# A change to a kernel

A Trainium2 kernel in Tile for eight cores. Each change is traced through the code before it is run; then its result is given, and at the end why.

## The inputs

From the reference program:

~~~python
D_MODEL = 1024
BATCH = 1
SEQ = 256
DEPTH = 2
CHUNK = 64
WINDOW = 128
WIN_CHUNKS = WINDOW // CHUNK
BAND = (WIN_CHUNKS + 1) * CHUNK
HEAD_DIM = 64
ATTN_WIDTH = D_MODEL // 2
N_Q_HEADS = ATTN_WIDTH // HEAD_DIM
N_KV_HEADS = N_Q_HEADS // 4
KV_WIDTH = N_KV_HEADS * HEAD_DIM
LRU_WIDTH = D_MODEL
LRU_BLOCKS = 16
LRU_BLOCK = LRU_WIDTH // LRU_BLOCKS
CONV_WIDTH = 4
LRU_C = 8.0
N_MEM = 256
MEM_HEADS = 4
MEM_WIDTH = D_MODEL // 2
MEM_HEAD_DIM = MEM_WIDTH // MEM_HEADS
N_BRANCH = 3
D_FF = 11 * D_MODEL // 4
EPS = 1e-6
IN_WIDTH = ATTN_WIDTH + 2 * KV_WIDTH + 2 * LRU_WIDTH + MEM_WIDTH + N_BRANCH * D_MODEL
kernel_name = 'hybrid_swa_rglru_memory_macaron'
~~~

The reference program's inputs, by name, type and shape, before any split over the cores:

~~~text
x: bfloat16 [1, 256, 1024]
mem: bfloat16 [1, 256, 1024]
ffn1_norm: bfloat16 [2, 1024]
ffn1_w_gate: bfloat16 [2, 1024, 2816]
ffn1_w_up: bfloat16 [2, 1024, 2816]
ffn1_w_down: bfloat16 [2, 2816, 1024]
mix_norm: bfloat16 [2, 1024]
w_in: bfloat16 [2, 1024, 6400]
gate_bias: bfloat16 [2, 3072]
attn_sinks: bfloat16 [2, 8]
w_attn_out: bfloat16 [2, 512, 1024]
conv_w: bfloat16 [2, 4, 1024]
conv_b: bfloat16 [2, 1024]
lru_wa: bfloat16 [2, 16, 64, 64]
lru_ba: bfloat16 [2, 1024]
lru_wx: bfloat16 [2, 16, 64, 64]
lru_bx: bfloat16 [2, 1024]
lru_lambda: bfloat16 [2, 1024]
w_lru_out: bfloat16 [2, 1024, 1024]
mem_norm: bfloat16 [2, 1024]
w_mem_kv: bfloat16 [2, 1024, 1024]
w_mem_out: bfloat16 [2, 512, 1024]
w_out: bfloat16 [2, 1024, 1024]
ffn2_norm: bfloat16 [2, 1024]
ffn2_w_gate: bfloat16 [2, 1024, 2816]
ffn2_w_up: bfloat16 [2, 1024, 2816]
ffn2_w_down: bfloat16 [2, 2816, 1024]
final_norm: bfloat16 [1024]
~~~

## The kernel

This version passes the check below.

~~~python
import numpy as np
import concourse.bass as bass
from concourse import mybir
BF = mybir.dt.bfloat16
F16 = mybir.dt.float16
F32 = mybir.dt.float32
I32 = mybir.dt.int32
ALU = mybir.AluOpType
ACTF = mybir.ActivationFunctionType
AX = mybir.AxisListType
CORES = ("core_a", "core_b", "hbm")
G8 = [list(range(8))]
DEPTH = 2
EPS = 1e-6
XR, YR, QK, CQ, VV, GG, WIN = 0, 128, 256, 384, 512, 576, 960
def input_shard_spec():
    return {
        "ffn1_w_gate": (None, None, CORES),
        "ffn1_w_up": (None, None, CORES),
        "ffn1_w_down": (None, CORES, None),
        "ffn2_w_gate": (None, None, CORES),
        "ffn2_w_up": (None, None, CORES),
        "ffn2_w_down": (None, CORES, None),
        "mix_norm": (None, CORES),
        "ffn2_norm": (None, CORES),
        "final_norm": (CORES,),
        "attn_sinks": (None, CORES),
        "w_attn_out": (None, None, CORES),
        "conv_w": (None, None, CORES),
        "conv_b": (None, CORES),
        "lru_wa": (None, CORES, None, None),
        "lru_ba": (None, CORES),
        "lru_wx": (None, CORES, None, None),
        "lru_bx": (None, CORES),
        "lru_lambda": (None, CORES),
        "w_lru_out": (None, None, CORES),
        "w_mem_out": (None, None, CORES),
        "w_out": (None, None, CORES),
    }
def _bias_table():
    q = np.arange(256)
    k = np.arange(256)
    dist = np.abs(q[:, None] - k[None, :]).astype(np.float32)
    dc = q[:, None] // 64 - k[None, :] // 64
    ok = (dc >= 0) & (dc <= 2)
    tab = np.zeros((8, 128, 384), np.float32)
    for h in range(8):
        b = np.where(ok, np.float32(2.0 ** (-(h + 1))) * dist, np.float32(1e30))
        tab[h, :, 0:128] = b[0:128, 0:128]
        tab[h, :, 128:384] = b[128:256, :]
    return tab
def kernel(tc, ins, outs):
    nc = tc.nc
    V, S, PE, GP, SY = nc.vector, nc.scalar, nc.tensor, nc.gpsimd, nc.sync
    NB = 2 * (10 * DEPTH)
    pid = nc.sync.partition_id()
    pidg = nc.gpsimd.partition_id()
    bias_tab = nc.inline_tensor(_bias_table(), name="alibi_bias")
    ident_np = nc.inline_tensor(np.eye(128, dtype=np.float32), name="ident_f32")
    from contextlib import ExitStack
    es = ExitStack()
    with es:
        const = es.enter_context(tc.sbuf_pool(name="const", bufs=1))
        wp = es.enter_context(tc.sbuf_pool(name="wp", bufs=1))
        wf = es.enter_context(tc.sbuf_pool(name="wf", bufs=2))
        evp = es.enter_context(tc.sbuf_pool(name="evp", bufs=1))
        wk = es.enter_context(tc.sbuf_pool(name="wk", bufs=2))
        pp = es.enter_context(tc.psum_pool(name="pp", bufs=8))
        def ps(shape, dt=F32):
            return pp.tile(shape, dt, name="ps", tag="ps")
        bufs = {}
        for l in range(DEPTH):
            for t in range(2):
                for nm, shp in (("b1", [128, 8, 128]), ("a1", [128, 8, 128]), ("s1", [128, 8, 2]), ("c", [128, 8, 2, 128]),
                                ("d", [128, 8, 128]), ("e", [128, 8, 128]), ("f", [128, 8, 2]), ("b2", [128, 8, 128]),
                                ("a2", [128, 8, 128]), ("s2", [128, 8, 2])):
                    if l == 0:
                        bufs[nm, l, t] = evp.tile(shp, BF, name=f"rx_{nm}_{t}")
                    else:
                        bufs[nm, l, t] = bufs[nm, 0, t]
        cc = es.enter_context(tc.collective(replica_groups=G8, shared_outs=[b[:] for k, b in bufs.items() if k[1] == 0], sems=NB))
        sem_of = {k: i for i, k in enumerate(bufs)}
        def send(key, src, pattern, alltoall=False):
            dst = bufs[key]
            sem = cc.sems[sem_of[key]]
            kw = {"rearrange": pattern} if alltoall else {"repeat": pattern}
            inc = cc.remote_dma_broadcast_einops(dst[:], src, remote_sem=sem, **kw)
            cc.wait_inc(sem, inc, acquire=[dst[:]])
        chain = []
        DEPTHQ = 3
        SYNC = mybir.DependencyInfo(mybir.DependencyClass.Sync, mybir.DependencyReason.DATA)
        def wload(out, in_):
            i = SY.dma_start(out=out, in_=in_)
            if len(chain) >= DEPTHQ:
                tc.add_manual_dep(i.ins, chain[-DEPTHQ].ins.name, SYNC, reason="pace weight loads")
            chain.append(i)
        def rows(ap):
            return ap.rearrange("(k p) n -> p k n", p=128)
        W = {}
        def load_ffn(n, l):
            for nm in ("gate", "up"):
                src = rows(ins[f"ffn{n}_w_{nm}"][l])
                tl = wf.tile([128, 8, 352], BF, name=f"w{nm}", tag=f"w{nm}")
                for k in (0, 4):
                    wload(tl[:, k:k + 4, :], src[:, k:k + 4, :])
                W[nm, n, l] = tl
            tl = wf.tile([128, 3, 1024], BF, name="wdown", tag="wdown")
            src = ins[f"ffn{n}_w_down"][l]
            wload(tl[:, 0:2, :], src[0:256, :].rearrange("(k p) n -> p k n", p=128))
            wload(tl[0:96, 2, :], src[256:352, :])
            W["down", n, l] = tl
        def load_memkv(l):
            tl = wp.tile([128, 8, 192], BF, name=f"wmkv{l}")
            src = rows(ins["w_mem_kv"][l])
            wload(tl[:, :, 0:128], src[:, :, bass.ds(pid // 2 * 128, 128)])
            wload(tl[:, :, 128:192], src[:, :, bass.ds(pid * 64 + 512, 64)])
            W["mkv", l] = tl
        def load_win(l):
            tl = wp.tile([128, 8, WIN], BF, name=f"win{l}")
            src = rows(ins["w_in"][l])
            hm = pid // 2
            for dst, off, n in ((XR, pid * 128 + 768, 128), (QK, pid * 64, 64),
                                (QK + 64, pid // 4 * 64 + 512, 64), (CQ, hm * 128 + 2816, 128),
                                (YR, pid * 128 + 1792, 128), (VV, pid // 4 * 64 + 640, 64), (GG, pid * 128 + 3328, 128),
                                (GG + 128, pid * 128 + 4352, 128), (GG + 256, pid * 128 + 5376, 128)):
                if dst == GG:
                    load_memkv(l)
                wload(tl[:, :, dst:dst + n], src[:, :, bass.ds(off, n)])
            W["in", l] = tl
        def load_br(l):
            tl = wp.tile([128, 8, 128], BF, name=f"wam{l}")
            wload(tl[0:64], ins["w_attn_out"][l].rearrange("(r p) n -> p r n", p=64))
            wload(tl[64:128], ins["w_mem_out"][l].rearrange("(r p) n -> p r n", p=64))
            W["am", l] = tl
            tl = wp.tile([128, 8, 128], BF, name=f"wlru{l}")
            wload(tl[:], rows(ins["w_lru_out"][l]))
            W["lru", l] = tl
            tl = wp.tile([128, 8, 128], BF, name=f"wout{l}")
            wload(tl[:], rows(ins["w_out"][l]))
            W["out", l] = tl
        x_tok = wp.tile([128, 2, 1024], BF, name="x_tok", tag="k4", bufs=3)
        xin = ins["x"][0].rearrange("(t p) n -> p t n", p=128)
        SY.dma_start(out=x_tok[:, 0, :], in_=xin[:, 0, :])
        SY.dma_start(out=x_tok[:, 1, :], in_=xin[:, 1, :])
        x_own = const.tile([128, 2, 128], BF, name="x_own")
        SY.dma_start(out=x_own[:], in_=xin[:, :, bass.ds(pid * 128, 128)])
        identf = const.tile([128, 128], F32, name="identf")
        S.dma_start(out=identf[:], in_=ident_np[:, :])
        prow0 = const.tile([8, 128], BF, name="prow0")
        S.dma_start(out=prow0[:], in_=ins["ffn1_norm"][0].rearrange("(k p) -> k p", p=128))
        prow = const.tile([128, 128], BF, name="prow")
        V.memset(prow[:], 0.0)
        GP.dma_start(out=prow[8:10, :], in_=ins["mix_norm"][:, :])
        GP.dma_start(out=prow[10:12, :], in_=ins["ffn2_norm"][:, :])
        GP.dma_start(out=prow[12:13, :], in_=ins["ffn1_norm"][1:2, bass.ds(pidg * 128, 128)])
        GP.dma_start(out=prow[13:14, :], in_=ins["final_norm"][:].rearrange("(o p) -> o p", o=1))
        GP.dma_start(out=prow[14:22, :], in_=ins["conv_w"].rearrange("l j c -> (l j) c"))
        GP.dma_start(out=prow[22:24, :], in_=ins["conv_b"][:, :])
        GP.dma_start(out=prow[24:26, :], in_=ins["lru_ba"][:, :])
        GP.dma_start(out=prow[26:28, :], in_=ins["lru_bx"][:, :])
        GP.dma_start(out=prow[28:30, :], in_=ins["lru_lambda"][:, :])
        GP.dma_start(out=prow[30:36, :], in_=ins["gate_bias"].rearrange("l (b c) -> (l b) c", b=3)[:, bass.ds(pidg * 128, 128)])
        GP.dma_start(out=prow[36:52, :], in_=ins["mem_norm"].rearrange("l (k p) -> (l k) p", p=128))
        sink_row = const.tile([1, 2], BF, name="sink_row")
        GP.dma_start(out=sink_row[:], in_=ins["attn_sinks"].rearrange("l o -> o l"))
        abias = const.tile([128, 384], F32, name="abias")
        GP.dma_start(out=abias[:], in_=bias_tab[bass.ds(pidg, 1), :, :].rearrange("o p k -> (o p) k"))
        load_ffn(1, 0)
        mem_tok = wp.tile([128, 2, 1024], BF, name="mem_tok", tag="k4", bufs=3)
        wload(mem_tok[:], ins["mem"][0].rearrange("(t p) n -> p t n", p=128))
        load_win(0)
        load_br(0)
        load_ffn(2, 0)
        load_ffn(1, 1)
        load_win(1)
        load_br(1)
        load_ffn(2, 1)
        blk = {}
        for l in range(DEPTH):
            for nm in ("wa", "wx"):
                tl = const.tile([128, 128], BF, name=f"blk_{nm}{l}")
                V.memset(tl[:], 0.0)
                for j in range(2):
                    GP.dma_start(out=tl[64 * j:64 * j + 64, 64 * j:64 * j + 64], in_=ins[f"lru_{nm}"][l, j])
                blk[nm, l] = tl
        identb = const.tile([128, 128], BF, name="identb")
        V.tensor_copy(identb[:], identf[:])
        identh = const.tile([128, 128], F16, name="identh")
        V.tensor_copy(identh[:], identf[:])
        onesf = const.tile([128, 128], F32, name="onesf")
        V.memset(onesf[:], 1.0)
        onesb = const.tile([128, 1], BF, name="onesb")
        V.memset(onesb[:], 1.0)
        onesrow = const.tile([1, 128], BF, name="onesrow")
        V.memset(onesrow[:], 1.0)
        g_ffn1_0 = const.tile([128, 8], F32, name="g_ffn1_0")
        pt = ps([128, 8], BF)
        PE.transpose(pt[:, :], prow0[:], identb[0:8, 0:8])
        V.tensor_copy(g_ffn1_0[:], pt[:])
        par = const.tile([128, 52], F32, name="par")
        def pcol(i):
            return par[:, i:i + 1]
        nsink = const.tile([128, 2], F32, name="nsink")
        cdec = const.tile([128, 2], F32, name="cdec")
        hbias = const.tile([128, 12], F32, name="hbias")
        convd = {}
        def load_params():
            pt = ps([128, 128], BF)
            PE.transpose(pt[:, :], prow[:], identb[:])
            V.tensor_copy(par[:], pt[:, 0:52])
            V.tensor_scalar(hbias[:], par[:, 24:36], 0.5, None, ALU.mult)
            pt = ps([128, 2])
            PE.matmul(pt[:], onesrow[:], sink_row[:], start=True, stop=True)
            V.tensor_scalar(nsink[:], pt[:], -1.0, None, ALU.mult)
        def load_params2():
            nlam = const.tile([128, 2], F32, name="nlam")
            V.tensor_scalar(nlam[:], par[:, 28:30], -1.0, None, ALU.mult)
            absl = const.tile([128, 2], F32, name="absl")
            V.tensor_tensor(absl[:], par[:, 28:30], nlam[:], ALU.max)
            el = const.tile([128, 2], F32, name="el")
            S.activation(el[:], absl[:], ACTF.Exp, scale=-1.0)
            sp = const.tile([128, 2], F32, name="sp")
            S.activation(sp[:], el[:], ACTF.Ln, bias=1.0)
            V.scalar_tensor_tensor(sp[:], nlam[:], 0.0, sp[:], ALU.max, ALU.add)
            V.tensor_scalar(cdec[:], sp[:], -4.0, None, ALU.mult)
            for l in range(DEPTH):
                for j in range(4):
                    cd = const.tile([128, 128], BF, name=f"convd{l}{j}")
                    V.tensor_scalar(cd[:], identb[:], pcol(14 + 4 * l + j), None, ALU.mult)
                    convd[l, j] = cd
        K1, K2 = 0.703952253, 2.38924456
        RC = 0.5 * K1 ** 3 * 32.0
        def rsqrt(x):
            y = wk.tile([128, 1], I32, name="nr_y0")
            V.tensor_scalar(y[:], x[:].bitcast(I32), -0.5, float(0x5F1FFFF9), ALU.mult, ALU.add)
            y = y[:].bitcast(F32)
            t = wk.tile([128, 1], F32, name="nr_t")
            V.scalar_tensor_tensor(t[:], y, x[:], y, ALU.mult, ALU.mult)
            z = wk.tile([128, 1], F32, name="nr_z")
            V.scalar_tensor_tensor(z[:], t[:], -K2, y, ALU.add, ALU.mult)
            V.scalar_tensor_tensor(t[:], z[:], x[:], z[:], ALU.mult, ALU.mult)
            r = wk.tile([128, 1], F32, name="nr_r", bufs=4)
            V.scalar_tensor_tensor(r[:], t[:], -3.0 / K1 ** 2, z[:], ALU.add, ALU.mult)
            return r
        def tok_sumsq(src):
            junk = wk.tile([128, 1024], BF, name="tn_junk", tag="k2", bufs=4)
            ss = wk.tile([128, 1], F32, name="tn_ss")
            S.activation(junk[:], src, ACTF.Square, accum_out=ss[:])
            return ss
        def tok_norm(src, ss):
            V.tensor_scalar(ss[:], ss[:], 1024 * EPS, None, ALU.add)
            r = rsqrt(ss)
            xn = wk.tile([128, 1024], F16, name="tn_xn", tag="k2", bufs=4)
            V.tensor_scalar(xn[:], src, r[:], RC, ALU.mult, ALU.mult)
            return xn
        xres = [const.tile([128, 128], F32, name=f"xres{t}") for t in range(2)]
        h0 = [wk.tile([128, 8, 128], F16, name=f"h0_{t}", bufs=1) for t in range(2)]
        def prep_x(t, ss):
            xn = tok_norm(x_tok[:, t, :], ss)
            p = ps([128, 8, 128], F16)
            for k in range(8):
                PE.transpose(p[:, k, :], xn[:, 128 * k:128 * k + 128], identh[:])
            for k in range(8):
                if k % 2 == 0:
                    S.activation(h0[t][:, k, :], p[:, k, :], ACTF.Copy, scale=g_ffn1_0[:, k:k + 1])
                else:
                    V.tensor_scalar(h0[t][:, k, :], p[:, k, :], g_ffn1_0[:, k:k + 1], None, ALU.mult)
            p = ps([128, 128], BF)
            PE.transpose(p[:], x_own[:, t, :], identb[:])
            S.copy(xres[t][:], p[:])
        kmem, vmem = {}, {}
        def mem_norm_T():
            ss = [tok_sumsq(mem_tok[:, t, :]) for t in range(2)]
            mT = wp.tile([128, 8, 256], F16, name="memT", tag="k4", bufs=3)
            for t in range(2):
                xn = tok_norm(mem_tok[:, t, :], ss[t])
                p = ps([128, 8, 128], F16)
                for k in range(8):
                    PE.transpose(p[:, k, :], xn[:, 128 * k:128 * k + 128], identh[:])
                S.copy(mT[:, :, 128 * t:128 * t + 128], p[:])
            return mT
        def mem_kv(l, mT):
            w = wp.tile([128, 8, 192], F16, name="wkv")
            for k in range(8):
                V.tensor_scalar(w[:, k, :], W["mkv", l][:, k, :], pcol(36 + 8 * l + k), None, ALU.mult)
            p = ps([128, 256])
            for k in range(8):
                PE.matmul(p[:], w[:, k, 0:128], mT[:, k, :], start=(k == 0), stop=(k == 7))
            kt = const.tile([128, 256], F16, name=f"kmem{l}")
            S.copy(kt[:], p[:])
            p = ps([128, 2, 64])
            for m in range(2):
                for k in range(8):
                    PE.matmul(p[:, m, :], mT[:, k, 128 * m:128 * m + 128], w[:, k, 128:192],
                              start=(k == 0), stop=(k == 7))
            vt = const.tile([128, 2, 64], F16, name=f"vmem{l}")
            S.activation(vt[:], p[:], ACTF.Copy, scale=1.0 / RC)
            kmem[l], vmem[l] = kt, vt
        STAT = {"a1": "s1", "e": "f", "a2": "s2"}
        def stats(key):
            return bufs[(STAT[key[0]],) + key[1:]]
        def norm_dve(key):
            ss = wk.tile([128, 1], F32, name="ss")
            V.tensor_reduce(ss[:], stats(key)[:], AX.XY, ALU.add)
            r = rsqrt(ss)
            dg = wk.tile([128, 128], F32, name="dg")
            V.tensor_scalar(dg[:], identf[:], r[:], RC, ALU.mult, ALU.mult)
            return r, dg
        def norm_bc(dg):
            p = ps([128, 128])
            PE.matmul(p[:], onesf[:], dg[:], start=True, stop=True)
            rb = wk.tile([128, 128], F32, name="rb", bufs=4)
            S.copy(rb[:], p[:])
            return rb
        def x_send(t, key, gcol):
            msg = wk.tile([128, 128], BF, name="msgx")
            V.tensor_scalar(msg[:], xres[t][:], pcol(gcol), None, ALU.mult)
            send(key, msg[:], "R p f -> S p R f")
        def x_stats(t, key):
            sq = wk.tile([128, 128], BF, name="sq")
            S.activation(sq[:], xres[t][:], ACTF.Square)
            p = ps([128, 1])
            PE.matmul(p[:], sq[:], onesb[:], start=True, stop=True)
            hl = wk.tile([128, 2], BF, name="hl")
            V.tensor_scalar(hl[:, 0:1], p[:], 128 * EPS, None, ALU.add)
            V.scalar_tensor_tensor(hl[:, 1:2], p[:], 128 * EPS, hl[:, 0:1], ALU.add, ALU.subtract)
            send((STAT[key[0]],) + key[1:], hl[:], "R p f -> S p R f")
        def ffn(n, l, t, key, okey, gcol):
            wg, wu = W["gate", n, l], W["up", n, l]
            rb = None
            if key is None:
                rhs = lambda k: h0[t][:, k, :]
            else:
                ev = bufs[key]
                rhs = lambda k: ev[:, k, :]
                _, dg = norm_dve(key)
            yield "n"
            hid = wk.tile([128, 3, 128], BF, name="hid")
            pgu = {}
            def mm(m, j):
                mw = 128 if m < 2 else 96
                if j == 0:
                    pgu[m] = ps([128, 2, 128])
                w = (wg, wu)[j]
                for k in range(8):
                    PE.matmul(pgu[m][0:mw, j, :], w[:, k, 128 * m:128 * m + mw], rhs(k), start=(k == 0), stop=(k == 7))
            def acts(ms):
                zs, ths = {}, {}
                for m in ms:
                    mw = 128 if m < 2 else 96
                    if rb is not None:
                        z = wk.tile([128, 128], F32, name="z", bufs=4)
                        V.tensor_tensor(z[0:mw], pgu[m][0:mw, 0, :], rb[0:mw], ALU.mult)
                        zs[m] = z[0:mw]
                    else:
                        zs[m] = pgu[m][0:mw, 0, :]
                for m in ms:
                    mw = 128 if m < 2 else 96
                    ths[m] = wk.tile([128, 128], F32, name="th", bufs=4)
                    S.activation(ths[m][0:mw], zs[m], ACTF.Tanh, scale=0.5)
                for m in ms:
                    mw = 128 if m < 2 else 96
                    V.scalar_tensor_tensor(ths[m][0:mw], ths[m][0:mw], 1.0, zs[m], ALU.add, ALU.mult)
                for m in ms:
                    mw = 128 if m < 2 else 96
                    V.tensor_tensor(hid[0:mw, m, :], ths[m][0:mw], pgu[m][0:mw, 1, :], ALU.mult)
            mm(0, 0)
            mm(0, 1)
            yield "a"
            mm(1, 0)
            yield "g"
            if key is not None:
                rb = norm_bc(dg)
            mm(1, 1)
            yield "u"
            acts((0, 1))
            yield "x"
            mm(2, 0)
            mm(2, 1)
            yield "b"
            acts((2,))
            yield "y"
            wd = W["down", n, l]
            part = wk.tile([128, 8, 128], BF, name="part", tag="k2", bufs=4)
            for ci, (a, b) in enumerate(((0, 3), (3, 6), (6, 8))):
                p = ps([128, b - a, 128])
                for m in range(a, b):
                    for k in range(3):
                        kw = 128 if k < 2 else 96
                        PE.matmul(p[:, m - a, :], wd[0:kw, k, 128 * m:128 * m + 128], hid[0:kw, k, :],
                                  start=(k == 0), stop=(k == 2))
                if ci == 1:
                    V.tensor_copy(part[:, a:b, :], p[:])
                else:
                    S.copy(part[:, a:b, :], p[:])
                if ci == 2:
                    send((f"b{n}", l, t), part[:], "R p S f -> S p R f", alltoall=True)
                yield "DEF"[ci]
            ev = bufs[f"b{n}", l, t]
            p = ps([128, 128])
            for r in range(8):
                PE.matmul(p[:], identb[:], ev[:, r, :], start=(r == 0), stop=(r == 7))
            if rb is None:
                V.scalar_tensor_tensor(xres[t][:], p[:], 0.25, xres[t][:], ALU.mult, ALU.add)
            else:
                d = wk.tile([128, 128], F32, name="dx")
                V.scalar_tensor_tensor(d[:], p[:], 0.25, rb[:], ALU.mult, ALU.mult)
                V.tensor_tensor(xres[t][:], xres[t][:], d[:], ALU.add)
            x_send(t, okey, gcol)
            yield "S"
            x_stats(t, okey)
            yield "X"
        xr_all = [const.tile([128, 260], F16, name=f"xr{l}") for l in range(DEPTH)]
        k_all = [const.tile([64, 256], F16, name=f"kk{l}") for l in range(DEPTH)]
        v_all = [const.tile([128, 2, 64], F16, name=f"vv{l}") for l in range(DEPTH)]
        h_all = [const.tile([128, 256], F32, name=f"hh{l}") for l in range(DEPTH)]
        for l in range(DEPTH):
            V.memset(xr_all[l][:, 0:3], 0.0)
        def exp_rows(src, nk, extra, nm):
            m = wk.tile([128, 1], F32, name=f"m_{nm}")
            V.tensor_reduce(m[:], src, AX.X, ALU.min)
            if extra is not None:
                V.tensor_tensor(m[:], m[:], extra, ALU.min)
            p = wk.tile([128, 256], F16, name=f"p_{nm}")
            den = wk.tile([128, 1], F32, name=f"den_{nm}")
            S.activation(p[:, 0:nk], src, ACTF.Exp, bias=m[:], scale=-1.0, accum_out=den[:])
            es_ = None
            if extra is not None:
                es_ = wk.tile([128, 1], F32, name=f"es_{nm}")
                S.activation(es_[:], extra, ACTF.Exp, bias=m[:], scale=-1.0)
            return p, den, es_
        def inv_diag(den, es_, nm):
            if es_ is not None:
                V.tensor_tensor(den[:], den[:], es_[:], ALU.add)
            V.reciprocal(den[:], den[:])
            dgp = wk.tile([128, 128], F16, name=f"dg_{nm}")
            S.activation(dgp[:], identh[:], ACTF.Copy, scale=den[:])
            return dgp
        def flip(p, dgp, nk, nm, eng):
            pT = ps([128, 2, 128])
            for j in range(nk // 128):
                PE.matmul(pT[:, j, :], p[:, 128 * j:128 * j + 128], dgp[:], start=True, stop=True)
            pS = wk.tile([128, 2, 128], F16, name=f"pS_{nm}")
            if eng == "v":
                V.tensor_copy(pS[:, 0:nk // 128, :], pT[:, 0:nk // 128, :])
            else:
                S.copy(pS[:, 0:nk // 128, :], pT[:, 0:nk // 128, :])
            return pS
        def mixer(l, t):
            ev = bufs["a1", l, t]
            w = W["in", l]
            ts = slice(128 * t, 128 * t + 128)
            r, dg = norm_dve(("a1", l, t))
            yield "n"
            def proj(out, c):
                for k in range(8):
                    PE.matmul(out, w[:, k, c:c + 128], ev[:, k, :], start=(k == 0), stop=(k == 7))
            pA = ps([128, 2, 128])
            proj(pA[:, 0, :], XR)
            pB = ps([128, 320])
            proj(pB[:, 0:128], QK)
            yield "p"
            proj(pB[:, 128:256], CQ)
            rb = norm_bc(dg)
            yield "q"
            xr = xr_all[l]
            V.tensor_tensor(xr[:, 3 + 128 * t:131 + 128 * t], pA[:, 0, :], rb[:], ALU.mult)
            q = wk.tile([64, 128], F16, name="q")
            V.tensor_tensor(q[:], pB[0:64, 0:128], rb[0:64], ALU.mult)
            V.tensor_tensor(k_all[l][:, ts], pB[64:128, 0:128], rb[64:128], ALU.mult)
            cq = wk.tile([128, 128], F16, name="cq")
            V.scalar_tensor_tensor(cq[:], pB[:, 128:256], -128.0 ** -0.5, rb[:], ALU.mult, ALU.mult)
            proj(pA[:, 1, :], YR)
            for k in range(8):
                PE.matmul(pB[:, 256:320], ev[:, k, :], w[:, k, VV:VV + 64], start=(k == 0), stop=(k == 7))
            S.activation(v_all[l][:, t, :], pB[:, 256:320], ACTF.Copy, scale=r[:])
            yield "r"
            pC = ps([128, 128])
            b0 = 128 * t
            for j in range(4):
                PE.matmul(pC[:], convd[l, j][:], xr[:, b0 + j:b0 + j + 128], start=(j == 0), stop=(j == 3))
            xc = wk.tile([128, 128], F16, name="xc")
            S.activation(xc[:], pC[:], ACTF.Identity, bias=pcol(22 + l))
            nk = 128 * (t + 1)
            pS_ = ps([128, 512])
            PE.matmul(pS_[:, 0:nk], q[:], k_all[l][:, 0:nk], start=True, stop=True)
            pM = ps([128, 256])
            PE.matmul(pM[:], cq[:], kmem[l][:], start=True, stop=True)
            sc = wk.tile([128, 256], F32, name="sc")
            ab = abias[:, 0:128] if t == 0 else abias[:, 128:384]
            V.scalar_tensor_tensor(sc[:, 0:nk], pS_[:, 0:nk], -0.125, ab, ALU.mult, ALU.add)
            yield "c"
            pG = ps([128, 3, 128])
            proj(pG[:, 0, :], GG)
            pR = ps([128, 2, 128])
            PE.matmul(pR[:, 0, :], blk["wa", l][:], xc[:], start=True, stop=True)
            PE.matmul(pR[:, 1, :], blk["wx", l][:], xc[:], start=True, stop=True)
            tr = wk.tile([128, 128], F32, name="tr")
            S.activation(tr[:], pR[:, 0, :], ACTF.Tanh, bias=hbias[:, l:l + 1], scale=0.5)
            a = wk.tile([128, 128], F32, name="a_l")
            S.activation(a[:], tr[:], ACTF.Exp, bias=cdec[:, l:l + 1], scale=cdec[:, l:l + 1])
            x1 = wk.tile([128, 128], F32, name="x1")
            S.activation(x1[:], a[:], ACTF.Square)
            S.activation(x1[:], x1[:], ACTF.Relu, bias=1.0, scale=-1.0)
            tg = wk.tile([128, 128], F32, name="tg")
            S.activation(tg[:], pR[:, 1, :], ACTF.Tanh, bias=hbias[:, 2 + l:3 + l], scale=0.5)
            yield "G"
            pa, dena, esa = exp_rows(sc[:, 0:nk], nk, nsink[:, l:l + 1], "a")
            pm, denm, _ = exp_rows(pM[:], 256, None, "m")
            proj(pG[:, 1, :], GG + 128)
            yield "e"
            proj(pG[:, 2, :], GG + 256)
            yi = wk.tile([128, 128], I32, name="sq_y")
            s1 = wk.tile([128, 128], F32, name="sq_t")
            s2 = wk.tile([128, 128], F32, name="sq_z")
            u = wk.tile([128, 128], F32, name="u_l")
            yr = wk.tile([128, 128], F32, name="yr")
            y2 = wk.tile([128, 128], F32, name="y2")
            V.tensor_scalar(yi[:], x1[:].bitcast(I32), -0.5, float(0x5F1FFFF9), ALU.mult, ALU.add)
            y0 = yi[:].bitcast(F32)
            V.tensor_tensor(s1[:], y0, y0, ALU.mult)
            V.tensor_tensor(yr[:], pA[:, 1, :], rb[:], ALU.mult)
            S.activation(y2[:], yr[:], ACTF.Square, scale=0.044715 ** 0.5)
            V.tensor_tensor(s1[:], s1[:], x1[:], ALU.mult)
            dga = inv_diag(dena, esa, "a")
            V.scalar_tensor_tensor(s2[:], s1[:], -K2, y0, ALU.add, ALU.mult)
            V.scalar_tensor_tensor(u[:], tg[:], 1.0, xc[:], ALU.add, ALU.mult)
            V.tensor_tensor(s1[:], s2[:], s2[:], ALU.mult)
            dgm = inv_diag(denm, None, "m")
            V.tensor_tensor(s1[:], s1[:], x1[:], ALU.mult)
            V.scalar_tensor_tensor(x1[:], u[:], 0.5 * K1 ** 3, x1[:], ALU.mult, ALU.mult)
            V.scalar_tensor_tensor(s1[:], s1[:], -3.0 / K1 ** 2, s2[:], ALU.add, ALU.mult)
            V.tensor_tensor(x1[:], x1[:], s1[:], ALU.mult)
            V.scalar_tensor_tensor(y2[:], y2[:], 1.0, yr[:], ALU.add, ALU.mult)
            S.activation(y2[:], y2[:], ACTF.Tanh, scale=0.7978845608028654)
            if t == 0:
                V.tensor_copy(x1[:, 0:1], u[:, 0:1])
            hh = h_all[l]
            init = 0.0 if t == 0 else hh[:, 127:128]
            V.tensor_tensor_scan(hh[:, ts], a[:], x1[:], init, ALU.mult, ALU.add)
            V.scalar_tensor_tensor(y2[:], y2[:], 1.0, yr[:], ALU.add, ALU.mult)
            msg = wk.tile([128, 2, 128], BF, name="msgc")
            V.scalar_tensor_tensor(msg[:, 1, :], hh[:, ts], 0.25, y2[:], ALU.mult, ALU.mult)
            yield "N"
            pST = flip(pa, dga, nk, "a", "s")
            pSM = flip(pm, dgm, 256, "m", "s")
            yield "f"
            pO = ps([128, 128])
            for j in range(t + 1):
                PE.matmul(pO[0:64, :], v_all[l][:, j, :], pST[:, j, :], start=(j == 0), stop=(j == t))
            for j in range(2):
                PE.matmul(pO[64:128, :], vmem[l][:, j, :], pSM[:, j, :], start=(j == 0), stop=(j == 1))
            S.activation(msg[:, 0, :], pO[:], ACTF.Copy, scale=RC)
            send(("c", l, t), msg[:], "R p j f -> S p R j f")
            yield "o"
            gz = wk.tile([128, 3, 128], F32, name="gz", bufs=1)
            V.tensor_tensor(gz[:], pG[:], rb[:].unsqueeze(1).to_broadcast([128, 3, 128]), ALU.mult)
            gt = wk.tile([128, 3, 128], F32, name="gt")
            for j in range(3):
                c = 6 + 3 * l + j
                S.activation(gt[:, j, :], gz[:, j, :], ACTF.Tanh, bias=hbias[:, c:c + 1], scale=0.5)
            yield "t"
            ev = bufs["c", l, t]
            p = ps([128, 2, 128])
            pm = ps([128, 128])
            for rr in range(8):
                PE.matmul(p[:, 0, :], W["am", l][0:64, rr, :], ev[0:64, rr, 0, :], start=(rr == 0), stop=(rr == 7))
                PE.matmul(pm[:], W["am", l][64:128, rr, :], ev[64:128, rr, 0, :], start=(rr == 0), stop=(rr == 7))
            m3 = wk.tile([128, 3, 128], F32, name="m3")
            pl = ps([128, 128])
            for rr in range(8):
                PE.matmul(pl[:], W["lru", l][:, rr, :], ev[:, rr, 1, :], start=(rr == 0), stop=(rr == 7))
            V.scalar_tensor_tensor(m3[:, 0, :], gt[:, 0, :], 1.0, p[:, 0, :], ALU.add, ALU.mult)
            V.scalar_tensor_tensor(m3[:, 2, :], gt[:, 2, :], 1.0, pm[:], ALU.add, ALU.mult)
            V.tensor_tensor(m3[:, 0, :], m3[:, 0, :], m3[:, 2, :], ALU.add)
            V.scalar_tensor_tensor(m3[:, 1, :], gt[:, 1, :], 1.0, pl[:], ALU.add, ALU.mult)
            msg = wk.tile([128, 128], BF, name="msgd")
            V.tensor_tensor(msg[:], m3[:, 0, :], m3[:, 1, :], ALU.add)
            send(("d", l, t), msg[:], "R p f -> S p R f")
            yield "B"
            ev = bufs["d", l, t]
            p = ps([128, 128])
            for rr in range(8):
                PE.matmul(p[:], W["out", l][:, rr, :], ev[:, rr, :], start=(rr == 0), stop=(rr == 7))
            V.scalar_tensor_tensor(xres[t][:], p[:], 0.5, xres[t][:], ALU.mult, ALU.add)
            x_send(t, ("e", l, t), 10 + l)
            yield "W"
            x_stats(t, ("e", l, t))
            yield "X"
        def final(t):
            ev = bufs["a2", DEPTH - 1, t]
            ss = wk.tile([128, 1], F32, name="ss")
            V.tensor_reduce(ss[:], stats(("a2", DEPTH - 1, t))[:], AX.XY, ALU.add)
            r = rsqrt(ss)
            rt = wk.tile([128, 1], F32, name="rt")
            V.tensor_scalar(rt[:], r[:], RC, None, ALU.mult)
            p = ps([128, 8, 128], BF)
            for k in range(8):
                PE.transpose(p[:, k, :], ev[:, k, :], identb[:])
            o = wk.tile([128, 8, 128], BF, name="osb", tag="k2", bufs=4)
            V.tensor_scalar(o[:, 0:4, :], p[:, 0:4, :], rt[:], None, ALU.mult)
            S.activation(o[:, 4:8, :], p[:, 4:8, :], ACTF.Copy, scale=rt[:])
            SY.dma_start(out=outs[0][0, 128 * t:128 * t + 128, :], in_=o[:].rearrange("p k f -> p (k f)"))
            yield "Z"
        def half(t):
            for l in range(DEPTH):
                yield from ffn(1, l, t, None if l == 0 else ("a2", l - 1, t), ("a1", l, t), 8 + l)
                yield from mixer(l, t)
                yield from ffn(2, l, t, ("e", l, t), ("a2", l, t), 12 if l == 0 else 13)
            yield from final(t)
        T2 = range(2)
        s0, s1_ = tok_sumsq(x_tok[:, 0, :]), tok_sumsq(x_tok[:, 1, :])
        prep_x(0, s0)
        prep_x(1, s1_)
        halves = [half(t) for t in T2]
        def steps(order):
            for c in order.split():
                got = next(halves[int(c[0])])
                assert got == c[1], (got, c)
        es.enter_context(tc.manual_schedule(engines={
            mybir.EngineType.PE, mybir.EngineType.DVE, mybir.EngineType.Activation, mybir.EngineType.Pool}))
        ffn_order = "0n 0a 0g 0u 1X 0x 0b 0y 1n 1a 1g 0D 0E 0F 1u 1x 1b 0S 1y 1D 0X 1E 1F"
        mix_order = "1S 0n 0p 0q 1X 0r 0c 0G 1n 0e 0N 1p 1q 0f 1r 0o 1c 1G 0t 1e 1N 0B 1f 1o 1t 0W 1B 0X"
        steps("0n 0a 0g 0u 0x 0b 0y 1n 1a 1g 0D 0E 0F")
        load_params()
        steps("1u 1x 1b 1y")
        load_params2()
        steps("1D 1E 1F")
        mT = mem_norm_T()
        mem_kv(0, mT)
        for l in range(DEPTH):
            if l > 0:
                steps("1S " + ffn_order)
            steps(("0S 0X " if l == 0 else "") + mix_order)
            if l == 0:
                mem_kv(1, mT)
            steps("1W " + ffn_order)
        steps("0Z 1S 1X 1Z")
~~~

## The check

Each version is built for the chip and then run in the instruction-level simulator with its race detector on. The run must end, and the outputs must be finite and agree with the reference within bounds. A version can fail by a data race, a semaphore race, a deadlock, NaN or inf, wrong values, a read of memory that it has not written, or a refusal by the build. The simulator fills memory that was never written with NaN and refuses most reads of bytes that still belong to an earlier tile. Tile gives a tile its slot at its first write; tiles of one tag take their slots in the order in which the code first writes them, while other ready work may be reordered; a deadlock over slots is found when the kernel is built.

## Change 1, to the kernel above

~~~diff
--- before.py
+++ after.py
@@ -202,13 +202,14 @@
             return par[:, i:i + 1]
         nsink = const.tile([128, 2], F32, name="nsink")
         cdec = const.tile([128, 2], F32, name="cdec")
-        hbias = const.tile([128, 12], F32, name="hbias")
+        hbias = const.tile([128, 14], F32, name="hbias")
         convd = {}
         def load_params():
             pt = ps([128, 128], BF)
             PE.transpose(pt[:, :], prow[:], identb[:])
             V.tensor_copy(par[:], pt[:, 0:52])
-            V.tensor_scalar(hbias[:], par[:, 24:36], 0.5, None, ALU.mult)
+            V.tensor_scalar(hbias[:, 0:12], par[:, 24:36], 0.5, None, ALU.mult)
+            V.tensor_scalar(hbias[:, 12:14], par[:, 10:12], 0.5, None, ALU.mult)
             pt = ps([128, 2])
             PE.matmul(pt[:], onesrow[:], sink_row[:], start=True, stop=True)
             V.tensor_scalar(nsink[:], pt[:], -1.0, None, ALU.mult)
@@ -296,6 +297,11 @@
             vt = const.tile([128, 2, 64], F16, name=f"vmem{l}")
             S.activation(vt[:], p[:], ACTF.Copy, scale=1.0 / RC)
             kmem[l], vmem[l] = kt, vt
+        FILL = []
+        def fill(n=1):
+            while n and FILL:
+                FILL.pop(0)()
+                n -= 1
         STAT = {"a1": "s1", "e": "f", "a2": "s2"}
         def stats(key):
             return bufs[(STAT[key[0]],) + key[1:]]
@@ -312,13 +318,19 @@
             rb = wk.tile([128, 128], F32, name="rb", bufs=4)
             S.copy(rb[:], p[:])
             return rb
-        def x_send(t, key, gcol):
+        def x_gain(t, gcol):
+            xg = wk.tile([128, 128], F32, name="xg")
+            S.activation(xg[:], xres[t][:], ACTF.Copy, scale=pcol(gcol))
+            return xg
+        def x_send(t, key, gain, d, xg):
             msg = wk.tile([128, 128], BF, name="msgx")
-            V.tensor_scalar(msg[:], xres[t][:], pcol(gcol), None, ALU.mult)
+            V.scalar_tensor_tensor(msg[:], d, gain, xg[:], ALU.mult, ALU.add)
             send(key, msg[:], "R p f -> S p R f")
-        def x_stats(t, key):
+        def x_square(t):
             sq = wk.tile([128, 128], BF, name="sq")
             S.activation(sq[:], xres[t][:], ACTF.Square)
+            return sq
+        def x_stats(t, key, sq):
             p = ps([128, 1])
             PE.matmul(p[:], sq[:], onesb[:], start=True, stop=True)
             hl = wk.tile([128, 2], BF, name="hl")
@@ -380,6 +392,7 @@
             yield "b"
             acts((2,))
             yield "y"
+            xg = x_gain(t, gcol)
             wd = W["down", n, l]
             part = wk.tile([128, 8, 128], BF, name="part", tag="k2", bufs=4)
             for ci, (a, b) in enumerate(((0, 3), (3, 6), (6, 8))):
@@ -389,26 +402,28 @@
                         kw = 128 if k < 2 else 96
                         PE.matmul(p[:, m - a, :], wd[0:kw, k, 128 * m:128 * m + 128], hid[0:kw, k, :],
                                   start=(k == 0), stop=(k == 2))
-                if ci == 1:
-                    V.tensor_copy(part[:, a:b, :], p[:])
-                else:
-                    S.copy(part[:, a:b, :], p[:])
+                S.copy(part[:, a:b, :], p[:])
                 if ci == 2:
                     send((f"b{n}", l, t), part[:], "R p S f -> S p R f", alltoall=True)
                 yield "DEF"[ci]
+            if rb is None:
+                gq = wk.tile([128, 1], F32, name="gq")
+                V.tensor_scalar(gq[:], pcol(gcol), 0.25, None, ALU.mult)
             ev = bufs[f"b{n}", l, t]
             p = ps([128, 128])
             for r in range(8):
                 PE.matmul(p[:], identb[:], ev[:, r, :], start=(r == 0), stop=(r == 7))
             if rb is None:
+                x_send(t, okey, gq[:], p[:], xg)
                 V.scalar_tensor_tensor(xres[t][:], p[:], 0.25, xres[t][:], ALU.mult, ALU.add)
             else:
                 d = wk.tile([128, 128], F32, name="dx")
                 V.scalar_tensor_tensor(d[:], p[:], 0.25, rb[:], ALU.mult, ALU.mult)
+                x_send(t, okey, pcol(gcol), d[:], xg)
                 V.tensor_tensor(xres[t][:], xres[t][:], d[:], ALU.add)
-            x_send(t, okey, gcol)
+            sq = x_square(t)
             yield "S"
-            x_stats(t, okey)
+            x_stats(t, okey, sq)
             yield "X"
         xr_all = [const.tile([128, 260], F16, name=f"xr{l}") for l in range(DEPTH)]
         k_all = [const.tile([64, 256], F16, name=f"kk{l}") for l in range(DEPTH)]
@@ -464,17 +479,19 @@
             rb = norm_bc(dg)
             yield "q"
             xr = xr_all[l]
-            V.tensor_tensor(xr[:, 3 + 128 * t:131 + 128 * t], pA[:, 0, :], rb[:], ALU.mult)
             q = wk.tile([64, 128], F16, name="q")
-            V.tensor_tensor(q[:], pB[0:64, 0:128], rb[0:64], ALU.mult)
-            V.tensor_tensor(k_all[l][:, ts], pB[64:128, 0:128], rb[64:128], ALU.mult)
             cq = wk.tile([128, 128], F16, name="cq")
-            V.scalar_tensor_tensor(cq[:], pB[:, 128:256], -128.0 ** -0.5, rb[:], ALU.mult, ALU.mult)
+            FILL.extend([
+                lambda: V.tensor_tensor(xr[:, 3 + 128 * t:131 + 128 * t], pA[:, 0, :], rb[:], ALU.mult),
+                lambda: V.tensor_tensor(q[:], pB[0:64, 0:128], rb[0:64], ALU.mult),
+                lambda: V.tensor_tensor(k_all[l][:, ts], pB[64:128, 0:128], rb[64:128], ALU.mult),
+                lambda: V.scalar_tensor_tensor(cq[:], pB[:, 128:256], -128.0 ** -0.5, rb[:], ALU.mult, ALU.mult)])
             proj(pA[:, 1, :], YR)
             for k in range(8):
                 PE.matmul(pB[:, 256:320], ev[:, k, :], w[:, k, VV:VV + 64], start=(k == 0), stop=(k == 7))
             S.activation(v_all[l][:, t, :], pB[:, 256:320], ACTF.Copy, scale=r[:])
             yield "r"
+            fill(9)
             pC = ps([128, 128])
             b0 = 128 * t
             for j in range(4):
@@ -517,28 +534,35 @@
             yr = wk.tile([128, 128], F32, name="yr")
             y2 = wk.tile([128, 128], F32, name="y2")
             V.tensor_scalar(yi[:], x1[:].bitcast(I32), -0.5, float(0x5F1FFFF9), ALU.mult, ALU.add)
+            fill()
             y0 = yi[:].bitcast(F32)
             V.tensor_tensor(s1[:], y0, y0, ALU.mult)
             V.tensor_tensor(yr[:], pA[:, 1, :], rb[:], ALU.mult)
             S.activation(y2[:], yr[:], ACTF.Square, scale=0.044715 ** 0.5)
+            GP.tensor_tensor(y2[:], y2[:], yr[:], ALU.mult)
+            GP.tensor_tensor(y2[:], y2[:], yr[:], ALU.add)
+            S.activation(y2[:], y2[:], ACTF.Tanh, scale=0.7978845608028654)
             V.tensor_tensor(s1[:], s1[:], x1[:], ALU.mult)
+            fill()
             dga = inv_diag(dena, esa, "a")
             V.scalar_tensor_tensor(s2[:], s1[:], -K2, y0, ALU.add, ALU.mult)
-            V.scalar_tensor_tensor(u[:], tg[:], 1.0, xc[:], ALU.add, ALU.mult)
+            fill()
             V.tensor_tensor(s1[:], s2[:], s2[:], ALU.mult)
             dgm = inv_diag(denm, None, "m")
+            V.scalar_tensor_tensor(u[:], tg[:], 1.0, xc[:], ALU.add, ALU.mult)
             V.tensor_tensor(s1[:], s1[:], x1[:], ALU.mult)
             V.scalar_tensor_tensor(x1[:], u[:], 0.5 * K1 ** 3, x1[:], ALU.mult, ALU.mult)
             V.scalar_tensor_tensor(s1[:], s1[:], -3.0 / K1 ** 2, s2[:], ALU.add, ALU.mult)
+            fill()
             V.tensor_tensor(x1[:], x1[:], s1[:], ALU.mult)
-            V.scalar_tensor_tensor(y2[:], y2[:], 1.0, yr[:], ALU.add, ALU.mult)
-            S.activation(y2[:], y2[:], ACTF.Tanh, scale=0.7978845608028654)
+            fill()
             if t == 0:
                 V.tensor_copy(x1[:, 0:1], u[:, 0:1])
             hh = h_all[l]
             init = 0.0 if t == 0 else hh[:, 127:128]
             V.tensor_tensor_scan(hh[:, ts], a[:], x1[:], init, ALU.mult, ALU.add)
             V.scalar_tensor_tensor(y2[:], y2[:], 1.0, yr[:], ALU.add, ALU.mult)
+            fill(9)
             msg = wk.tile([128, 2, 128], BF, name="msgc")
             V.scalar_tensor_tensor(msg[:, 1, :], hh[:, ts], 0.25, y2[:], ALU.mult, ALU.mult)
             yield "N"
@@ -570,22 +594,26 @@
             pl = ps([128, 128])
             for rr in range(8):
                 PE.matmul(pl[:], W["lru", l][:, rr, :], ev[:, rr, 1, :], start=(rr == 0), stop=(rr == 7))
-            V.scalar_tensor_tensor(m3[:, 0, :], gt[:, 0, :], 1.0, p[:, 0, :], ALU.add, ALU.mult)
-            V.scalar_tensor_tensor(m3[:, 2, :], gt[:, 2, :], 1.0, pm[:], ALU.add, ALU.mult)
-            V.tensor_tensor(m3[:, 0, :], m3[:, 0, :], m3[:, 2, :], ALU.add)
-            V.scalar_tensor_tensor(m3[:, 1, :], gt[:, 1, :], 1.0, pl[:], ALU.add, ALU.mult)
             msg = wk.tile([128, 128], BF, name="msgd")
-            V.tensor_tensor(msg[:], m3[:, 0, :], m3[:, 1, :], ALU.add)
-            send(("d", l, t), msg[:], "R p f -> S p R f")
+            FILL.extend([
+                lambda: V.scalar_tensor_tensor(m3[:, 0, :], gt[:, 0, :], 1.0, p[:, 0, :], ALU.add, ALU.mult),
+                lambda: V.scalar_tensor_tensor(m3[:, 2, :], gt[:, 2, :], 1.0, pm[:], ALU.add, ALU.mult),
+                lambda: V.tensor_tensor(m3[:, 0, :], m3[:, 0, :], m3[:, 2, :], ALU.add),
+                lambda: V.scalar_tensor_tensor(m3[:, 1, :], gt[:, 1, :], 1.0, pl[:], ALU.add, ALU.mult),
+                lambda: (V.tensor_tensor(msg[:], m3[:, 0, :], m3[:, 1, :], ALU.add),
+                         send(("d", l, t), msg[:], "R p f -> S p R f"))])
+            xg = x_gain(t, 10 + l)
             yield "B"
+            fill(9)
             ev = bufs["d", l, t]
-            p = ps([128, 128])
+            pw = ps([128, 128])
             for rr in range(8):
-                PE.matmul(p[:], W["out", l][:, rr, :], ev[:, rr, :], start=(rr == 0), stop=(rr == 7))
-            V.scalar_tensor_tensor(xres[t][:], p[:], 0.5, xres[t][:], ALU.mult, ALU.add)
-            x_send(t, ("e", l, t), 10 + l)
+                PE.matmul(pw[:], W["out", l][:, rr, :], ev[:, rr, :], start=(rr == 0), stop=(rr == 7))
+            x_send(t, ("e", l, t), hbias[:, 12 + l:13 + l], pw[:], xg)
+            V.scalar_tensor_tensor(xres[t][:], pw[:], 0.5, xres[t][:], ALU.mult, ALU.add)
+            sq = x_square(t)
             yield "W"
-            x_stats(t, ("e", l, t))
+            x_stats(t, ("e", l, t), sq)
             yield "X"
         def final(t):
             ev = bufs["a2", DEPTH - 1, t]
@@ -612,15 +640,22 @@
         s0, s1_ = tok_sumsq(x_tok[:, 0, :]), tok_sumsq(x_tok[:, 1, :])
         prep_x(0, s0)
         prep_x(1, s1_)
+        warm = const.tile([128, 256], BF, name="warm")
+        V.memset(warm[:], 0.0)
         halves = [half(t) for t in T2]
         def steps(order):
             for c in order.split():
+                if c[0] == "w":
+                    p = ps([128, 256])
+                    for _ in range(int(c[1:])):
+                        PE.matmul(p[:], identb[:], warm[:], start=True, stop=True)
+                    continue
                 got = next(halves[int(c[0])])
                 assert got == c[1], (got, c)
         es.enter_context(tc.manual_schedule(engines={
             mybir.EngineType.PE, mybir.EngineType.DVE, mybir.EngineType.Activation, mybir.EngineType.Pool}))
-        ffn_order = "0n 0a 0g 0u 1X 0x 0b 0y 1n 1a 1g 0D 0E 0F 1u 1x 1b 0S 1y 1D 0X 1E 1F"
-        mix_order = "1S 0n 0p 0q 1X 0r 0c 0G 1n 0e 0N 1p 1q 0f 1r 0o 1c 1G 0t 1e 1N 0B 1f 1o 1t 0W 1B 0X"
+        ffn_order = "0n 0a 1X 0g 0u 0x 0b 0y 1n 1a 1g 0D 0E 0F 1u 1x 1b 0S 1y w6 0X 1D 1E 1F w8"
+        mix_order = "1S 0n 0p 1X 0q 0r 0c 0G 1n 0e 1p 1q 1r 0N 0f 1c 0o 1G 0t 1e 0B 1N 1f 0W 1o 1t 0X 1B"
         steps("0n 0a 0g 0u 0x 0b 0y 1n 1a 1g 0D 0E 0F")
         load_params()
         steps("1u 1x 1b 1y")
~~~

### Trace

1. Hunks in order.
 - `hbias` goes from 12 to 14 columns; columns 12:14 get 0.5 × `par[:, 10:12]`.
 - `FILL`/`fill` is a host-side list of deferred closures.
 - `x_gain` is a new ScalarE read of `xres[t]` and `pcol(gcol)` into tag `xg`. `x_send` now takes `d`, a gain and `xg`. `x_square` is split from `x_stats`.
 - ffn: `x_gain` runs after `yield "y"`, all `part` copies go to ScalarE, `gq` is added, and `x_send` precedes the `xres` update.
 - Mixer after "q": four VectorE products are deferred, with `fill(9)` after `yield "r"`.
 - Step N: fills are interleaved, two GpSimd products on `y2` are added, and `u` moves.
 - Step B: five deferred closures, one of which sends "d". `p` becomes `pw` in step W.
 - Tail: a `warm` tile, `w6`/`w8` tokens with tag `ps`, and new step orders.

2. `hbias`. `par` columns 10 and 11 are the two `ffn2_norm` rows (`prow[10:12, :]`), and the old call was `x_send(t, ("e", l, t), 10 + l)`. The new message is pw × 0.5·g + xres·g, equal to g·(xres + 0.5·pw). The 0.25 path with `gq` is the same algebra. The values hold.

3. `x_gain` in the ffn: who writes `pcol(gcol)` before the first read? `pcol(i)` is `par[:, i:i + 1]`. The only write of `par` is in `load_params()`: `V.tensor_copy(par[:], pt[:, 0:52])`. The generator segment after `yield "y"` runs when step "D" is requested. It begins with `xg = x_gain(t, gcol)`, so "D" is where the read is emitted.

4. The first calls, by hand. `steps("0n 0a 0g 0u 0x 0b 0y 1n 1a 1g 0D 0E 0F")` is followed by `load_params()`. Token `0y` runs `acts((2,))` and stops at `yield "y"`. Token `0D` resumes half 0 with n = 1, l = 0, t = 0, gcol = 8. It emits `S.activation(xg[:], xres[t][:], ACTF.Copy, scale=pcol(gcol))`, a read of `par[:, 8:9]`. Tokens `0E` and `0F` follow, and only then does `load_params()` emit the write of `par`.

5. Could another earlier write cover those bytes? `par = const.tile([128, 52], F32, name="par")` has no memset. `prep_x` uses `g_ffn1_0`, a different tile filled from `prow0`. `mem_kv` uses `pcol(36 + ...)` but runs after `steps("1D 1E 1F")`. No earlier write exists.

6. Could dependency tracking reorder the copy in front of the read? Dependencies come from the traced access history, so a write traced after a read is a write-after-read and must follow it. ScalarE and VectorE are also both listed in `tc.manual_schedule`. Nothing puts the write first. In the old code the first `pcol(8)` use was in `x_send`, in step `0S`, after `load_params()`. Half 1's `1D` also comes after it, so only half 0 in layer 0 is hit. `gq` sits after the "F" yield and therefore runs in step S, also after the write. Finding: `0D` reads `par` before any write.

7. Closures in `FILL`: is a name rebound before its call? After "q" they use `xr, q, cq, pA, pB, rb, ts, t, l`. Half 0's four run at the `fill(9)` opening `0c`, directly after `0r`. Half 1's four, queued in `1r`, run inside `0N`, before `1c`. They belong to half 1's generator frame, where those names are still unchanged. Step B's closures use `p, pm, pl, m3, gt, msg, l, t`. Renaming the later tile to `pw` keeps `p` bound. Half 0's five run in `1N`, before `0W`; half 1's run at `1W`'s `fill(9)`. The "d" send therefore precedes the `ev` reads in W.

8. Step N arithmetic. Square with scale sqrt(0.044715) gives 0.044715·yr². The GpSimd multiply by `yr` and add of `yr` give yr + 0.044715·yr³, the old tanh argument. `y2` and `yr` are SBUF fp32 tiles, so the rule in the Trainium skill's PSUM page, that GpSimd cannot touch PSUM, is respected. `u` is still computed before its uses in the `x1` product and the t == 0 copy.

9. VectorE operands in `x_send`: `p`/`pw` is the only PSUM tensor, while `xg` and the scalar are in SBUF. The same page allows at most one PSUM tensor input, so these are legal.

10. PSUM slots, eight of tag `ps`, in the new mixer order. `0p` holds pA0 and pB0. `0c` peaks at pA0, pC, pS_, pM. After `0e`, pA0 and pG0 remain; `1p` and `1q` raise that to five with the `norm_bc` tile. `0N` frees pA0 and, through the fills, pB1. `1G` peaks at pG0, pA1, pM1, pG1, pR = 5. `0B` has pA1, pG1, p, pm, pl = 5, and `1N` frees four of them. A warm-up tile has no later reader to hold it. No slot cycle appears.

11. `wk` tags with two slots: `xg` of half 0 is consumed in `0W` before `1B` writes its own, and in the ffn `0S` precedes `1D`. `sq`, `msgd` and `gt` have at most one live tile per half. Layer 0's first phase has xg0 from `0D` and xg1 from `1D` live together, exactly two. That closes.

12. `w6`, `w8`: `c[0] == "w"` is tested before `int(c[0])`. `warm` is memset and `identb` is written, the output is [128, 256] fp32, 1 KiB in one bank, and every matmul has start and stop set. Nothing reads the result.

13. Weighing. The read of `par[:, 8:9]` in `0D` precedes the sole write of `par` on every schedule and every core. If it reached the simulator, the scale would be NaN fill and would pass through `xg` into the first "a1" message; the unwritten read itself comes earlier. No slot deadlock or illegal operand was found that would come before it. The forecast is a failure by a read of memory never written, at the first `x_gain`.

Verdict before the run: it reads memory that it has not written, or goes out of bounds (chance of passing: 3 in 100).

### Result

The version read memory that it had not written, or went out of bounds.

~~~text
concourse.bass_interp.WorkerFailure: Worker process crashed during simulation: 1 (exit code 1), 2 (exit code 1), 3 (exit code 1), 4 (exit code 1), 5 (exit code 1), 6 (exit code 1), 7 (exit code 1), 8 (exit code 1)
Worker 1 raised RuntimeError: Attempt to read data for sbuf tensor par_273 (id: 66) accessed memory that's uninitialized
(The other workers' errors are in this exception's `raised`, and on stderr.)
~~~

## Trying a fix

Steps 3 to 5 of the trace found this fault: the refused tensor `par_273` is the tile `par`, whose column 8 `x_gain` reads in `0D`. A repair can trace `load_params()` before that token. Splitting the first order there keeps the early gain product and every other position.

~~~diff
--- before.py
+++ after.py
@@ -657,7 +657,7 @@
         ffn_order = "0n 0a 1X 0g 0u 0x 0b 0y 1n 1a 1g 0D 0E 0F 1u 1x 1b 0S 1y w6 0X 1D 1E 1F w8"
         mix_order = "1S 0n 0p 1X 0q 0r 0c 0G 1n 0e 1p 1q 1r 0N 0f 1c 0o 1G 0t 1e 0B 1N 1f 0W 1o 1t 0X 1B"
-        steps("0n 0a 0g 0u 0x 0b 0y 1n 1a 1g 0D 0E 0F")
+        steps("0n 0a 0g 0u 0x 0b 0y 1n 1a 1g")
         load_params()
-        steps("1u 1x 1b 1y")
+        steps("0D 0E 0F 1u 1x 1b 1y")
         load_params2()
         steps("1D 1E 1F")
~~~

With the write of `par` traced before `0D`, every `pcol` read becomes a tracked read after it. At the new place only two `ps` tiles of half 1 are live, and the two of `load_params()` are released at once, so eight slots suffice. The transpose depends only on loads traced earlier. The remaining risk is a second fault hidden behind the first, in the deferred closures or the new orders; recounting them shows no slot cycle. Chance of passing: 88 in 100.

The patched version passed the check.

The run confirms that the reorder, two changed lines, cures the fault and that no second one showed; the version was not run on a chip. It gives up having `0D` to `0F` ahead of the parameter work, which now comes first in PE order; VectorE order is unchanged, because `0D` to `0F` hold no VectorE instruction. Emitting `x_gain` after the "F" yield would also do. "depends only on loads" is false: the transpose also needs `V.memset(prow[:], 0.0)` and the VectorE copy into `identb`.

## Why change 1 failed

The deciding rule is emission order plus the checker's refusal of unwritten bytes: a write traced after a read waits for it. Before the change, `pcol(gcol)` was first used in the S segment, and `0S` follows `load_params()`.

A chip would be harmed (not run): the code makes ScalarE scale by leftover SBUF bytes, and `xg` is added into the `msgx` sent to every core as "a1".

The trace in hindsight. The forecast was right, by the right cause. Steps 3 to 5 decided it, and step 6 shut the reordering door correctly.

Step 1 is false in its words "two GpSimd products on `y2`"; the code has one `ALU.mult` and one `ALU.add`, as step 8 itself states.

Recounted and right: five PSUM tiles live in `1q`, `1G` and `0B`, two `xg` tiles after `1D`, 1 KiB for a warm-up output. The pass of the patched version, which keeps the deferred closures, warm-up matmuls and mixer order, agrees with steps 7 to 12 under the simulator.

To carry over. When a change hoists a read of a parameter tile into an earlier generator segment, find which step token emits that segment first, and check that the call that writes the tile is emitted before that token.
